# A change to a kernel

A Trainium2 kernel in raw Bass. Each change is traced through the code before it is run; then its result is given, and at the end why.

## The inputs

From the reference program:

~~~python
D_MODEL = 1024
BATCH = 1
SEQ = 256
DEPTH = 1
GRID_W = 64
CTX_LEN = 256
M_HEADS = 8
M_QK_DIM = 64
M_V_DIM = 128
M_QK = M_HEADS * M_QK_DIM
M_V = M_HEADS * M_V_DIM
M_CHUNK = 64
H_HEADS = 8
H_K_DIM = 128
H_V_DIM = 128
H_K = H_HEADS * H_K_DIM
H_V = H_HEADS * H_V_DIM
H_CHUNK = 16
FFN_HIDDEN = 2816
N_MOD = 9
EPS = 1e-6
PROJ_SIZES = (M_QK, M_QK, M_V, M_V, 2 * M_HEADS, 2 * M_HEADS,
              H_K, 2 * H_K, H_V, H_V, D_MODEL, D_MODEL)
DEPTH_2 = 2
D_FF = 2816
NSA_HEADS = 8
NSA_GROUPS = 2
NSA_HPG = NSA_HEADS // NSA_GROUPS
NSA_DH = 64
CMP_BLOCK = 32
CMP_STRIDE = 16
CMP_HIDDEN = 256
SEL_BLOCK = 64
SEL_TOPN = 16
WINDOW = 512
Q_BLOCK = 64
GLA_HEADS = 4
GLA_DK = 128
GLA_DV = 256
GLA_RANK = 16
GLA_TAU = 16.0
GLA_CHUNK = 64
REL_BUCKETS = 32
REL_MAX_DIST = 1024
NEG = -1e30
D_IN = sum(W_IN_SPLITS)
_drawn_inputs = setup_inputs
def setup_inputs(seed=0):
    out = dict(first_inputs(seed))
    for name, value in second_inputs(seed + 1).items():
        if name != "x":
            out[name + "_2"] = value
    return out
def setup_inputs(seed=0):
    import zlib
    import numpy as np
    out = dict(_drawn_inputs(seed))
    spreads = {}
    factors = {'mlstm_norm': 4.247,
     'hgrn_lb_logits': 5.844,
     'hgrn_norm': 2.743,
     'cmp_pos_k_2': 4.309,
     'gla_a_b_2': 2.905,
     'ffn2_norm': 3.015}
    for name, (base, spread) in spreads.items():
        noise = np.random.default_rng([zlib.crc32(name.encode()), seed]).standard_normal(out[name].shape)
        drawn = base * np.exp(spread * noise) if base else spread * noise
        out[name] = jnp.asarray(drawn.astype(out[name].dtype))
    for name, factor in factors.items():
        out[name] = (out[name] * factor).astype(out[name].dtype)
    return out
~~~

## The kernel

This version passes the check below. Parts that the changes do not touch are left out, as marked.

~~~python
import math
import numpy as np
import concourse.bass as bass
from concourse import mybir
from contextlib import ExitStack
F32 = mybir.dt.float32
F32R = mybir.dt.float32r
I32 = mybir.dt.int32
ALU = mybir.AluOpType
ACT = mybir.ActivationFunctionType
AX = mybir.AxisListType
P = 128
D = 1024
KD = D // P
S = 256
ST = S // P
# ... lines 17 to 19 left out
CW = 4
FIRST = 16512
SLOTS = 4
EPS = 1e-6
MODS = ((0, 1), (3, 4), (6, 7), (2, 5), (8,))
MOD_TILES = 14
def build(nc, t, out):
    ctx = ExitStack()
    with ctx:
        def sb(name, shape, dt=F32):
            return ctx.enter_context(nc.sbuf_tensor(name, shape, dt))
        def sem(name):
            return ctx.enter_context(nc.semaphore(name))
        ring = sb("ring", [P, SLOTS, CW, N])
        xT = sb("xT", [P, KD, 2 * S])
        ARENA = 26 * 1024
        arena = sb("arena", [P, ARENA])
        AT_XT = FIRST + 4 * SLOTS * CW * N
        AT_ARENA = AT_XT + 4 * KD * 2 * S
        def parts(name, at, *shape):
            return nc.alloc_sbuf_tensor_at(name, [P, *shape], F32R, offset=at)
        ring_r = parts("ring_parts", FIRST, SLOTS, CW, N)
        xT_r = parts("xT_parts", AT_XT, KD, 2 * S)
        X = sb("X", [P, 2 * ST, D])
# ... lines 44 to 49 left out
        modT = sb("modT", [P, 48, 2])
        normA = sb("normA", [P, 5, KD])
# ... lines 52 to 56 left out
        rstd = sb("rstd", [P, 4])
# ... lines 58 to 74 left out
        xTl = room(13312, KD, 2 * S)
        xTl_r = parts("xT_low_parts", AT_ARENA + 4 * 13312, KD, 2 * S)
        high = parts("ring_high", AT_ARENA + 4 * 17408, SLOTS, CW * N)
        AT_XN = AT_ARENA + 4 * ARENA + 4 * 2 * ST * D
        gh4 = parts("g_high_wide", AT_XN, 2, 2 * S)
        gl4 = parts("g_low_wide", AT_XN + 4 * D, 2, 2 * S)
        gf = room(0, 2, S)
        gh2 = parts("g_high", AT_ARENA + 4 * 1024, 4, S)
        gl2 = parts("g_low", AT_ARENA + 4 * 2048, 4, S)
# ... lines 84 to 93 stand in the diff
        gainB = room(3072, D)
        qm = room(4096, 4, S)
        km = room(5120, 4, 2 * S)
        va = room(17408, 4, H, P + 1)
        om = room(8192, ST, D)
        gmx = X[:, 2:4, :]
# ... lines 100 to 110 left out
        part = room(4096, 4, N)
# ... lines 112 to 145 left out
        gains2 = sb("gains2", [P, 6, KD])
# ... lines 147 to 190 left out
        mix_early = [parts("mix_high0", AT_XN, CW * N), parts("mix_high1", AT_XN + 8 * D, CW * N),
                     parts("mix_high2", AT_ARENA + 4 * 20080, CW * N), parts("mix_high3", AT_ARENA + 4 * 5120, CW * N)]
        mix_late = [parts("mix_high4", AT_ARENA + 4 * 24176, CW * N), mix_early[1],
                    parts("mix_high5", AT_ARENA + 4 * 13928, CW * N), parts("mix_high6", AT_ARENA + 4 * 1536, CW * N)]
        MOVED = (32, 0, 26, 15)
        def mix_high(l, m):
            if l < 0:
                if m < 24:
# ... lines 199 to 204 stand in the diff
        acc, trb, misc = bank[0:4], bank[4:6], bank[6:8]
        side = bank[2:4]
        turn = bank[4:8]
        gla_out = [bank[0], bank[1], bank[4], bank[5]]
# ... lines 209 to 223 left out
        gl4_done = sem("wide_hidden_low")
        g4_read = sem("wide_hidden_read")
# ... lines 226 to 231 stand in the diff
        tr_out = sem("transposed_out")
        sc_done = sem("sc_done")
# ... lines 234 to 239 left out
        mod_kept = sem("modulation_kept")
# ... lines 241 to 243 left out
        mod_done = sem("mod_done")
# ... lines 245 to 248 left out
        rstd_done = sem("rstd_on_diagonal")
        x_turned = sem("normalized_turned")
        x_whole = sem("normalized_whole")
        x_split = sem("normalized_split")
# ... lines 253 to 284 left out
        pre_out = [sem(f"pre_products_out{i}") for i in range(8)]
# ... lines 286 to 303 left out
        mix_low_ready = sem("mixer_low_parts")
# ... lines 305 to 338 left out
        NCH = t["stream"].shape[0]
# ... lines 340 to 364 left out
        QUAD = KD
        def ffn_order(nt):
# ... lines 367 to 369 left out
            for f in range(FT):
                order.append(("up", f))
# ... lines 372 to 379 stand in the diff
        def _(sp):
            for j in range(SLOTS):
                sp.dma_start(ring[:, j], t["stream"][j]).then_inc(loaded[j], 16)
            turns, whole = NCH // SLOTS, (QUAD + MOD_TILES + 2) // SLOTS + 1
            for n in range(SLOTS, SLOTS * whole):
# ... lines 385 to 400 left out
        def _(pe):
            c = Count()
            owed = []
            def mm(o, l, r, start, stop, inc=None):
# ... lines 405 to 407 left out
                elif owed:
                    m.then_inc(owed.pop(), 1)
# ... lines 410 to 434 left out
            def quad_part(q, k, w, inc=None):
                groups = 2 * len(MODS[q])
# ... lines 437 to 439 left out
            def quad_turn(q):
                pe.wait_ge(mod_row, q + 1)
                if q:
                    pe.wait_ge(mod_kept, q)
# ... lines 444 to 447 left out
            def gate_row(n):
                q, g, r = GATE_ROWS[n][:3]
                pe.wait_ge(mod_row, q + 1)
                if n == 0:
                    pe.wait_ge(mod_kept, 3)
# ... lines 453 to 456 left out
                mm(bank[6 + n % 2][:, :], pick[rows_, r, :], modrow[rows_, q % 2, :], True, True, bc_full)
            def modulation():
# ... lines 459 to 464 stand in the diff
                    c.chunk += 1
                quad_turn(0)
            def beside_up(f):
                for s in range(2 if f < MOD_TILES else 0):
# ... lines 469 to 478 left out
                    owed.append(mod_read[s])
                if f in (5, 9):
                    quad_turn((f - 1) // 4)
# ... lines 482 to 505 stand in the diff
                settled()
# ... lines 507 to 510 left out
                def up_tile(j, f):
# ... lines 512 to 523 stand in the diff
                            if nt == 4:
                                x = xT_r[:, k, 0:T]
                                mm(o[:, :], wl, x, k == 0, False)
                                mm(o[:, :], wh, xTl_r[:, k, 0:T], False, False)
                                mm(o[:, :], wh, x, False, k == KD - 1, inc)
                            elif k == 0:
                                mm(o[:, :], wh, xT_r[:, k, :], True, False)
# ... lines 531 to 535 left out
                def down_tile(j, i):
                    low_wait(j)
                    fs = (2 * i, 2 * i + 1)
                    last_chunk = i == FT // 2 - 1
                    pe.wait_ge(gl4_done if nt == 4 else g_done, c.f + fs[last_chunk] + 1)
# ... lines 541 to 691 left out
            def quad(src, between):
                turned = c.tr + 2
                for part_ in range(2):
                    for i in range(4):
# ... lines 696 to 701 left out
                        if i == 0:
                            pe.wait_ge(tr_out, turned - 2 + 2 * part_)
# ... lines 704 to 872 left out
            def group_done():
                owed.append(read[(c.chunk + 1) % SLOTS])
                c.chunk += 2
                c.mix += 2
            def pre_bank():
# ... lines 878 to 898 stand in the diff
                            mm(b[0:rows, 0:span], wh, whole[:, k, 0:span], False, k == KD - 1,
                               pre_full if k == KD - 1 else None)
                    for b, ts_ in ts:
                        for k in range(CW * part, CW * part + CW):
                            wl, wh = mix_weights(k, slice(0, width), True)
                            mm3(b[:, 0:width], whole[:, k, ts_], rest[:, k, ts_], wl, wh, k == 0, k == KD - 1,
                                pre_full if k == KD - 1 else None)
                    if part == 0:
                        owed.append(read[c.chunk % SLOTS])
                        if between:
                            pe.wait_ge(x_split, turned)
                            between()
                group_done()
# ... lines 912 to 943 left out
            def compress_sum(x, m):
                pe.wait_ge(pre_out[m % 8], m // 8 + 1)
# ... lines 946 to 949 left out
            def key_out():
                pe.wait_ge(hid_done, 2 * c.layer - 1)
# ... lines 952 to 956 left out
            def value_out():
                pe.wait_ge(hid_done, 2 * c.layer)
# ... lines 959 to 963 left out
            def far_weights():
                pe.wait_ge(gl_g, 3 * c.layer - 2)
# ... lines 966 to 970 left out
                pe.wait_ge(gl_g, 3 * c.layer - 1)
# ... lines 972 to 978 left out
            def near_weights():
                pe.wait_ge(gl_g, 3 * c.layer)
                b = side_wait()
                for st in range(2):
                    for hh in range(4):
                        for half in range(2):
                            at, ks = 64 * (4 * st + hh), slice(st * P + 64 * half, st * P + 64 * half + 64)
# ... lines 986 to 999 left out
            def attention():
# ... lines 1001 to 1054 left out
                for s in range(H + 1):
# ... lines 1056 to 1061 left out
                    beside(s)
                    if s:
# ... lines 1064 to 1079 stand in the diff
                first = compress(0)
                pre_group(range(4))
                compress_sum(0, first)
                second = compress(1)
                pre_group(range(4))
# ... lines 1085 to 1088 left out
                pe.wait_ge(pre_out[m % 8], m // 8 + 1)
# ... lines 1090 to 1109 left out
                flips(y2, 0)
                flips(y2, 1)
# ... lines 1112 to 1126 stand in the diff
        @block.scalar
        def _(act):
            c = Count()
            def step(ins):
                c.seq += 1
                ins.then_inc(act_seq, 1)
# ... lines 1133 to 1145 stand in the diff
                    act.dma_start(gateB[rows_, 1:3, :], t["adab"][2 * g:2 * g + 2, 0:4 * N]).then_inc(more_consts, 16)
                for g in range(2):
# ... lines 1148 to 1152 left out
                act.dma_start(gains2[:, :, :], t["gains2"]).then_inc(late_consts, 16)
                sqrt_table()
            def beside_up(f):
                if f == 1:
                    lower_bounds()
                for n in (f - 14, f - 13) if f in (14, 16, 18, 20) else ():
                    act.wait_ge(bc_full, n + 1)
                    slot, half, scale = GATE_ROWS[n][3:]
                    act.activation(gateB[:, slot, half * N:(half + 1) * N], bank[6 + n % 2][:, :], ACT.Copy,
# ... lines 1162 to 1168 stand in the diff
                        act.wait_ge(resid, c.resid - 2 * nt + q + 1)
                    elif source == "products":
                        m = c.side - 4 + q
                        act.wait_ge(side_out[m % 2], m // 2 + 1)
                    c.squares += 1
                    if q >= 4:
                        act.wait_ge(squares, c.squares - 4)
                    act.activation(junk[:, q % 4, :], X[:, t_, n * N:(n + 1) * N], ACT.Square, scale=D ** -0.5,
                                   accum_out=ss[:, n, t_:t_ + 1]).then_inc(squares, 1)
                    if n:
                        c.sd += 1
                        act.wait_ge(var_done, c.sd)
                        act.wait_ge(squares, c.squares)
                        act.activation(sd[:, t_:t_ + 1], ss[:, 1, t_:t_ + 1], ACT.Sqrt,
                                       bias=var[:, t_:t_ + 1]).then_inc(sd_done, 1)
                if a_of is None:
# ... lines 1185 to 1200 stand in the diff
                act.wait_ge(loaded[ch % SLOTS], 16 * (ch // SLOTS + 1))
                act.activation(high[:, ch % SLOTS, :],
                               ring[:, ch % SLOTS].rearrange("p a b -> p (a b)"), ACT.Copy).then_inc(high_ready, 1)
# ... lines 1204 to 1219 left out
            def ffn(nt, then_ffn=False, then_mix=None):
# ... lines 1221 to 1240 left out
                def ahead(j):
# ... lines 1242 to 1248 left out
                for j, (what, i) in enumerate(ffn_order(nt)):
# ... lines 1250 to 1263 left out
                    elif what == "up":
# ... lines 1265 to 1268 left out
                        ahead(j)
                    else:
                        ahead(j)
                if nt == 2:
# ... lines 1273 to 1278 stand in the diff
            def mlstm():
                act.dma_start(biasB, t["bT"][0:1, 0:3 * D].to_broadcast([P, 3 * D])).then_inc(bias_in, 16)
# ... lines 1281 to 1288 left out
                step(act.activation(br, br, ACT.Exp, scale=-1.0))
# ... lines 1290 to 1296 stand in the diff
                mix_split(-1, 4)
                act.wait_ge(rows_c, 2)
                act.activation(lfr[:, 0:S], lfr[:, 0:S], ACT.Exp, scale=-1.0).then_inc(em_done, 1)
# ... lines 1300 to 1302 left out
                def exps(h):
# ... lines 1304 to 1306 left out
                    for d in range(2):
                        for n in range(4):
                            lo = P if (n == 1 and d == 0) else 0
                            hi = P if (n == 0 and d == 1) else S
                            ins = act.activation(Pm[d][:, n, lo:hi], trb[1][:, d * S + lo:d * S + hi], ACT.Exp,
                                                 bias=gcol[:, n, 32 * d + h:32 * d + h + 1])
                        ins.then_inc(d_done, 1)
                def head_squares(h):
                    act.wait_ge(h_done, h + 1)
                    for tt in range(2):
                        at = H * tt + h
                        ins = act.activation(hn_junk[:, tt, :], Hm[:, tt, h * P:(h + 1) * P], ACT.Square,
                                             scale=P ** -0.5, accum_out=ssq[:, at:at + 1])
# ... lines 1320 to 1325 left out
                for s in range(H):
# ... lines 1327 to 1336 left out
                    if s == 7:
                        sides(15)
                        act.activation(gmx, gmx, ACT.Sigmoid).then_inc(merge_gate, 1)
                        act.activation(grid_high[:, :, S:2 * S], xT_r[:, :, S:2 * S], ACT.Copy).then_inc(ctx_kept, 1)
# ... lines 1341 to 1347 left out
                act.activation(grid_low[:, :, S:2 * S], xTl_r[:, :, S:2 * S], ACT.Copy).then_inc(ctx_kept, 1)
# ... lines 1349 to 1362 left out
            def hgrn():
# ... lines 1364 to 1367 left out
                def head_squares(hg, tt):
                    act.wait_ge(acc_full, c.acc + 1)
                    for hh in range(4):
                        at = 8 * hg + 4 * tt + hh
                        ins = act.activation(hv_junk[:, hh, :], acc[c.acc % 4][:, hh * P:(hh + 1) * P], ACT.Square,
                                             scale=P ** -0.5, accum_out=ssq[:, at:at + 1])
# ... lines 1374 to 1381 left out
                def query(hg, j):
                    act.wait_ge(acc_full, c.acc + 1)
                    act.activation(qh[:, j, :], acc[c.acc % 4][:, 0:S], ACT.Silu,
                                   bias=bF[:, 8 + 4 * hg + j:9 + 4 * hg + j]).then_inc(evac[c.acc % 4], 1)
# ... lines 1386 to 1391 left out
                for hg in range(2):
# ... lines 1393 to 1399 left out
                    for d in range(2):
                        mix_split(-1, 28 + 8 * hg + 2 * d)
                        for j in range(4):
# ... lines 1403 to 1406 left out
                            act.activation(FX[d][:, :, j, :], b, ACT.Sigmoid,
                                           bias=bF[:, col:col + 1]).then_inc(evac[c.acc % 4], 1)
# ... lines 1409 to 1477 left out
                split(c.block, 0)
# ... lines 1479 to 1485 stand in the diff
                c.pre += 1
            def side_take(*outs):
                act.wait_ge(side_full, c.side + 1)
                b = side[c.side % 2]
                for dst, src, func, scale in outs:
                    ins = act.activation(dst, src(b), func, scale=scale)
                ins.then_inc(side_out[c.side % 2], 1)
                c.side += 1
            def compress_act(x):
# ... lines 1495 to 1497 left out
                act.wait_ge(pre_out[n % 8], n // 8 + 1)
                step(act.activation(e_, e_, ACT.Ln, bias=1.0))
                act.activation(e_, e_, ACT.Exp, scale=-1.0).then_inc(hid_exp, 1)
            def query_take(j):
                pre_take((qhL[:, j, :], lambda b: b[:, 0:S], ACT.Copy, 128 ** -0.5))
            def attention():
# ... lines 1504 to 1510 left out
                def turned(h):
# ... lines 1512 to 1521 left out
                def log_decays():
                    act.wait_ge(gl_a, c.layer)
                    step(act.activation(dec[:, 0, :, :], dec[:, 0, :, :], ACT.Exp, scale=-1.0))
                    act.activation(dec[:, 0, :, :], dec[:, 0, :, :], ACT.Ln, bias=1.0).then_inc(gl_l, 1)
                def decays():
                    for l in range(2):
                        act.wait_ge(gl_d, 3 * c.layer - 2 + l)
                        v = dec[:, l, :, :].rearrange("p h (n a b) -> p (h n) a b", a=2, b=P >> l)
                        act.activation(v[:, :, 1, :], v[:, :, 1, :], ACT.Exp)
                        act.activation(v[:, :, 0, :], v[:, :, 0, :], ACT.Exp, scale=-1.0).then_inc(gl_e, 1)
                    act.wait_ge(gl_d, 3 * c.layer)
# ... lines 1533 to 1537 left out
                def sigmoid_rest(v, done):
# ... lines 1539 to 1541 left out
                    act.activation(v, v, ACT.Exp, scale=-1.0).then_inc(done, 1)
# ... lines 1543 to 1554 left out
                def beside(s):
# ... lines 1556 to 1563 left out
                    elif s == 6:
                        act.wait_ge(rb_done, c.layer)
# ... lines 1566 to 1576 left out
                for s in range(H + 1):
                    if s:
                        turned(s - 1)
                    if s < H:
                        exps(s)
                    beside(s)
                    if s:
# ... lines 1584 to 1593 stand in the diff
                act.dma_start(ab, t["ab"][l]).then_inc(layer_in, 16)
                act.dma_start(gainC, t["ggain"][l:l + 1].to_broadcast([P, D])).then_inc(layer_in, 16)
                mix_split(l, 2)
                mix_split(l, 3)
                c.pre += 2
# ... lines 1599 to 1623 left out
                act.wait_ge(pre_out[n % 8], n // 8 + 1)
# ... lines 1625 to 1628 left out
                for i in range(4):
                    c.glo += 1
                    act.wait_ge(gl_o, c.glo)
                    for hh in range(2):
                        ins = act.activation(gl_junk[:, hh, 0:S], gla_out[i][:, hh * S:(hh + 1) * S], ACT.Square,
                                             scale=S ** -0.5, accum_out=ssq[:, 2 * i + hh:2 * i + hh + 1])
# ... lines 1635 to 1652 left out
                c.side += 4
                c.y += 4
# ... lines 1655 to 1673 stand in the diff
            layer(0)
            layer(1)
            norm(2, "residual")
        @block.vector
        def _(dve):
# ... lines 1679 to 1690 left out
            def quad_keep(q):
                dve.wait_ge(mod_turned, q + 1)
                dve.tensor_copy(modT[:, 16 * q:16 * q + 16, :].rearrange("p (g j) r -> p g j r", j=4),
                                bank[6][:, 0:32].rearrange("p (j g r) -> p g j r", j=4, r=2)).then_inc(mod_kept, 1)
                dve.wait_ge(mod_kept, q + 1)
                for r in range(2 if q < 2 else 1):
                    c.mod += 1
                    dve.scalar_tensor_tensor(out=normA[:, 2 * q + r, :], in0=modT[:, 16 * q + 8:16 * q + 16, r],
                                             scalar=1.0, in1=gains[:, q, :], op0=ALU.add,
                                             op1=ALU.mult).then_inc(mod_done, 1)
                dve.wait_ge(mod_done, c.mod)
            def modulation():
# ... lines 1703 to 1711 stand in the diff
                    lower_bounds()
                if f in (4, 8, 12):
# ... lines 1714 to 1718 left out
            def rstds(nt):
# ... lines 1720 to 1724 left out
                for t_ in range(nt):
                    c.sd += 1
# ... lines 1727 to 1747 stand in the diff
                w = ring[:, slot].rearrange("p a b -> p (a b)")
                dve.tensor_tensor(out=ring_r[:, slot].rearrange("p a b -> p (a b)"), in0=w, in1=high[:, slot, :],
                                  op=ALU.subtract).then_inc(low_ready, 1)
            def mix_low(l, m):
                slot = (mix_chunk[l + 1] + m) % SLOTS
                dve.wait_ge(mix_high_ready, split_before(l, m + 1))
                w = ring[:, slot].rearrange("p a b -> p (a b)")
                dve.tensor_tensor(out=ring_r[:, slot].rearrange("p a b -> p (a b)"), in0=w, in1=mix_high(l, m),
                                  op=ALU.subtract).then_inc(mix_low_ready, 1)
# ... lines 1757 to 1764 left out
            def ffn(nt, update, then_ffn=False, then_mix=None):
# ... lines 1766 to 1769 left out
                def ahead(j):
# ... lines 1771 to 1827 left out
            def gated(slot_of):
                def update(t_, n, src, out_of):
                    cols = slice(n * N, (n + 1) * N)
                    c.turn = 1 - c.turn
                    part = tmp[:, c.turn, :]
# ... lines 1833 to 1841 left out
            def evacuate(dst, fn):
                dve.wait_ge(acc_full, c.acc + 1)
                fn(dst, acc[c.acc % 4]).then_inc(evac[c.acc % 4], 1)
                c.acc += 1
            def mlstm():
# ... lines 1847 to 1980 left out
                to_grid(grid_low, xTl_r).then_inc(permuted, 1)
# ... lines 1982 to 2002 left out
            def hgrn():
# ... lines 2004 to 2016 left out
                def collect(hg, l, d):
                    dve.wait_ge(lv_p[1 - d], 7 * hg + l + d)
                    dve.copy_predicated(Pd, masks[:, 2 * l + d, :].unsqueeze(1).to_broadcast([P, 8, 64]),
                                        bank[4 + d][:, :].rearrange("p (a b) -> p a b", b=64)).then_inc(lv_p[d], 1)
                def diagonal(hg):
# ... lines 2022 to 2024 left out
                    dve.tensor_copy(Pd, bank[6][:, :].rearrange("p (a b) -> p a b", b=64)).then_inc(dg_out, 1)
# ... lines 2026 to 2147 left out
            def residual(update):
# ... lines 2149 to 2164 left out
            def side_give(fn):
                dve.wait_ge(side_full, c.side + 1)
                fn(side[c.side % 2]).then_inc(side_out[c.side % 2], 1)
                c.side += 1
            def one_over_one_plus(v):
                step(dve.tensor_scalar(v, v, 1.0, None, ALU.add))
# ... lines 2171 to 2177 stand in the diff
            def compress_hid(x):
                dve.wait_ge(hid_exp, 2 * c.layer - 1 + x)
                o, e_ = (v[:, 2 * x:2 * x + 2, :] for v in (hid, hid_e))
                dve.tensor_tensor(out=o, in0=o, in1=e_, op=ALU.mult).then_inc(hid_done, 1)
            def attention(l):
# ... lines 2183 to 2199 left out
                def scale(h):
# ... lines 2201 to 2211 left out
                def turned(h):
# ... lines 2213 to 2217 left out
                def sums():
                    dve.wait_ge(gl_l, c.layer)
# ... lines 2220 to 2232 left out
                def operands():
                    for u in range(2):
                        dve.wait_ge(gl_e, 3 * c.layer - 2 + u)
# ... lines 2236 to 2240 left out
                    dve.wait_ge(gl_e, 3 * c.layer)
# ... lines 2242 to 2266 left out
                def beside(s):
# ... lines 2268 to 2281 left out
                    elif s == 4:
                        dve.wait_ge(rb_sig, 2 * c.layer)
# ... lines 2284 to 2292 left out
                for s in range(H + 1):
                    if s < H:
                        maxima(s)
                    if s:
                        turned(s - 1)
                    if s < H:
                        scale(s)
                    beside(s)
# ... lines 2301 to 2309 stand in the diff
                dve.memset(Lb[:, :, 768:800], 0.0).then_inc(pad_set, 1)
                dve.wait_ge(pad_set, l + 1)
                dve.wait_ge(layer_in, LAYER * c.layer)
# ... lines 2313 to 2341 left out
                dve.wait_ge(ga_exp, c.layer)
# ... lines 2343 to 2351 left out
                dve.wait_ge(pre_out[n % 8], n // 8 + 1)
# ... lines 2353 to 2388 left out
                for g in range(2):
                    for t_ in range(2):
                        mix_low(l, 34 + 2 * g + t_)
                        part = merge[:, 2 * g + t_, :]
# ... lines 2393 to 2403 left out
                for n in range(2):
                    if n == 1:
                        low(c.block, 0)
                        low(c.block, 1)
# ... lines 2408 to 2414 stand in the diff
                    pass
                for n in range(2):
                    for t_ in range(2):
                        cols = slice(n * N, (n + 1) * N)
# ... lines 2419 to 2435 stand in the diff
            layer(0)
            layer(1)
# ... lines 2438 to 2440 left out
        def _(gp):
# ... lines 2442 to 2462 left out
            for n in range(2):
                for t_ in range(2):
                    cols = slice(n * N, (n + 1) * N)
                    gp.wait_ge(out_done, 2 * n + t_ + 1)
# ... lines 2467 to 2473 stand in the diff
LAYER = 16 * 5
# ... lines 2475 to 2494 left out
    for cols in col_lists:
# ... lines 2496 to 2498 left out
def kernel(**inputs):
# ... lines 2500 to 2507 left out
    halves = [r(0, N), r(N, 2 * N)]
    def add_quad(w):
        gs = list(groups_of(w, halves))
        for part in range(2):
# ... lines 2512 to 2575 left out
    for n, at in enumerate((I0, I0 + 8, F0, F0 + 8)):
# ... lines 2577 to 2620 left out
~~~

## The check

Each version is built for the chip and then run in the instruction-level simulator with its race detector on. The run must end, and the outputs must be finite and agree with the reference within bounds. A version can fail by a data race, a semaphore race, a deadlock, NaN or inf, wrong values, a read of memory that it has not written, or a refusal by the build. The simulator fills memory that was never written with NaN and refuses most reads of bytes that still belong to an earlier tile. The race detector takes semaphore waits and drains, with what follows from them, as order. Queue order serves between TensorE's matmuls and transposes, except in the row-tile case below; on another engine it does not order a compute instruction's write after an earlier compute instruction's read, whatever the distance. It also counts as data races, when nothing orders them, two engines on one PSUM bank and 32-partition quadrant, reads included; two matmuls from different row tiles of one tiling mode into one bank and quadrant; and two Pool instructions in which different Q7 cores both read or both write the same 16 partitions, the cores being counted from each operand's start partition. A wait on an engine's compute instruction covers its earlier compute instructions. Most reads of SBUF or PSUM bytes last written under another tensor's name are refused, padding included.

## Change 1, to the kernel above

~~~diff
--- before.py
+++ after.py
@@ -84,10 +84,10 @@
         cross = room(3072, 2, 2, S)
         both = room(4096, 2, 2, S)
         sil2 = room(5120, 2, S)
-        def x_low(nt, k, t_, parts=False):
+        def x_low(nt, ks, parts=False):
             if nt == 4:
-                return (xTl_r if parts else xTl)[:, k, t_ * P:(t_ + 1) * P]
-            return (xT_r if parts else xT)[:, k, S + t_ * P:S + (t_ + 1) * P]
+                return (xTl_r if parts else xTl)[:, ks, :]
+            return (xT_r if parts else xT)[:, ks, S:2 * S]
         H = 8
         wg = room(8192, KD, P)
         biasB = room(0, 3 * D)
@@ -199,6 +199,9 @@
                     return first_high[3 if m in (18, 21) else m % 3][:, :]
                 return grid_highs[m % 2 if m < 44 else m % 4][:, :]
             return (mix_late if m >= MOVED[m % 4] else mix_early)[m % 4][:, :]
+        PRE_FIRST, PRE_LAYER = 8, 29
+        def pre_of(n):
+            return n % 8 if n < PRE_FIRST else (n - PRE_FIRST) % PRE_LAYER % 8
         LEVELS = 8
         pair = [ctx.enter_context(nc.psum_tensor(f"pair{i}", [P, 2, N], F32)) for i in range(4)]
         bank = [pair[i // 2][:, i % 2, :] for i in range(8)]
@@ -226,6 +229,7 @@
         f_step = sem("hidden_step")
         consts = sem("consts_loaded")
         more_consts = sem("more_consts_loaded")
+        inputs = sem("inputs_loaded")
         acc_full = sem("acc_full")
         evac = [sem(f"evacuated{i}") for i in range(4)]
         tr_full = sem("transposed")
@@ -372,8 +376,11 @@
                 if f % 2 == 0 and 2 <= f <= FT - 4:
                     order.append(("down", f // 2 - 1))
             return order + [("down", FT // 2 - 2), ("down", FT // 2 - 1)]
-        def norm_bank(nt, t_, h):
-            return bank[4 * h + t_] if nt == 4 else bank[4 + 2 * t_ + h]
+        def norm_bank(nt, u):
+            return bank[u] if nt == 4 else bank[4 + u]
+        def norm_slices(nt, u):
+            return range(u * 4 // nt, (u + 1) * 4 // nt)
+        NORM = {4: KD, 2: KD // 2}
         def up(v, i, per):
             return v if i is None else v + i * per
         @block.sync
@@ -459,6 +466,8 @@
                 pe.wait_ge(consts, FIRST_CONSTS)
                 pe.wait_ge(sc_done, 1)
                 for k in range(KD):
+                    if k == KD - 2:
+                        norm(4, range(0, 4))
                     chunk_wait(c.chunk)
                     quad_part(0, k, ring[:, c.chunk % SLOTS], mod_full if k == KD - 1 else None)
                     owed.append(read[c.chunk % SLOTS])
@@ -482,24 +491,24 @@
                 if f in (13, 15, 17, 19):
                     gate_row(f - 13)
                     gate_row(f - 12)
-            def norm(nt, for_ffn=False):
-                for h in range(2):
-                    for t_ in range(nt):
-                        if h == 0:
-                            pe.wait_ge(rstd_done, c.rstd + t_ + 1)
-                        for j in range(4):
-                            k = 4 * h + j
-                            m = pe.matmul(norm_bank(nt, t_, h)[:, j * P:(j + 1) * P], X[:, t_, k * P:(k + 1) * P],
+            def norm(nt, groups=None):
+                first = groups is None or groups.start == 0
+                for u in groups or range(NORM[nt]):
+                    if u == 6 and groups:
+                        pe.wait_ge(mod_kept, 1)
+                    for k in norm_slices(nt, u):
+                        for t_ in range(nt):
+                            if first and k == 0:
+                                pe.wait_ge(rstd_done, c.rstd + t_ + 1)
+                            at = (k - norm_slices(nt, u).start) * nt * P + t_ * P
+                            m = pe.matmul(norm_bank(nt, u)[:, at:at + P], X[:, t_, k * P:(k + 1) * P],
                                           diag[:, t_, :], start=True, stop=True)
-                            if owed and j == 0:
+                            if owed and t_ == 0:
                                 m.then_inc(owed.pop(), 1)
-                        m.then_inc(x_turned, 1)
-                c.rstd += nt
-                c.turned += 2 * nt
-                if for_ffn:
-                    c.split += 2 * nt
-                else:
-                    pe.wait_ge(x_whole, c.turned)
+                    m.then_inc(x_turned, 1)
+                if first:
+                    c.rstd += nt
+                    c.split += NORM[nt]
             def ffn(nt):
                 block_chunk.append(c.chunk)
                 T = nt * P
@@ -512,12 +521,15 @@
                     low_wait(j)
                     if f >= 2:
                         pe.wait_ge(prod4_done if nt == 4 else both_done, c.f + f - 1)
-                    for q in range(4):
-                        part, half = divmod(q, 2) if f == 0 else divmod(q, 2)[::-1]
+                    steps = [(half, range(KD)) for half in range(2)]
+                    if f == 0:
+                        steps = [(half, norm_slices(nt, u)) for u in range(NORM[nt]) for half in range(2)]
+                    for half, ks in steps:
                         if f == 0 and half == 0:
-                            pe.wait_ge(x_split, c.split - (0 if part else nt))
+                            u = ks.start * nt // 4
+                            pe.wait_ge(x_split, c.split - NORM[nt] + max(u + 1, 2))
                         o = pair[f % 2][:, half, :]
-                        for k in range(4 * part, 4 * part + 4):
+                        for k in ks:
                             wl, wh = weights(j, 2 * k + half, P)
                             last = half == 1 and k == KD - 1
                             inc = (up4_full if nt == 4 else up_full) if last else None
@@ -878,21 +890,23 @@
                 if c.pre >= 8:
                     pe.wait_ge(pre_out[c.pre % 8], c.pre // 8)
                 c.pre += 1
-                return bank[(c.pre - 1) % 8]
+                return bank[pre_of(c.pre - 1)]
             def pre_settled(banks):
-                for r in range(8):
-                    if r in banks:
-                        n = (c.pre - 1 - r) // 8 * 8 + r
-                        pe.wait_ge(pre_out[r], n // 8 + 1)
+                for n in range(c.pre - 8, c.pre):
+                    if pre_of(n) in banks:
+                        pe.wait_ge(pre_out[n % 8], n // 8 + 1)
             def pre_group(features, tokens=(), rows=P, cols=None, width=N, x=None, span=S, turned=None, between=None):
                 whole, rest = x or x_parts
                 fs = [(pre_bank(), j * P if cols is None else cols) for j in features]
                 ts = [(pre_bank(), slice(t_ * P, (t_ + 1) * P)) for t_ in tokens]
                 for part in range(2):
-                    if turned is not None:
-                        pe.wait_ge(x_split, turned - (0 if part else 4))
-                    for b, at in fs:
-                        for k in range(CW * part, CW * part + CW):
+                    halves = [range(CW * part, CW * part + CW)]
+                    if turned is not None and part == 0 and span == S:
+                        halves = [range(0, 2), range(2, 4)]
+                    for ks, (b, at) in [(ks, f) for ks in halves for f in fs]:
+                        if turned is not None and (b, at) == fs[0]:
+                            pe.wait_ge(x_split, turned - (4 if span == S else 8) + (ks.stop // 2 if span == S else ks.stop))
+                        for k in ks:
                             wl, wh = mix_weights(k, slice(at, at + rows), True)
                             mm(b[0:rows, 0:span], wl, whole[:, k, 0:span], k == 0, False)
                             mm(b[0:rows, 0:span], wh, rest[:, k, 0:span], False, False)
@@ -1064,16 +1078,15 @@
                         values(s - 1)
                 c.ns += H
             def layer():
-                norm(2, True)
+                norm(2)
                 ffn(2)
                 mix_chunk.append(c.chunk)
                 c.mix = 0
-                norm(2, True)
-                pe.wait_ge(x_split, c.split)
-                if not c.layer:
+                norm(2)
+                c.layer += 1
+                pre_group(range(4), turned=c.split)
+                if c.layer == 1:
                     bias_toeplitz()
-                c.layer += 1
-                pre_group(range(4))
                 pre_group(range(4))
                 pe.wait_ge(layer_in, LAYER * c.layer)
                 pe.wait_ge(layer_masks, 16)
@@ -1112,15 +1125,15 @@
                 pe.wait_ge(tr_out, c.tr)
                 for n in range(2):
                     side_pair((yT_high, yT_low))
-                norm(2, True)
+                norm(2)
                 ffn(2)
             modulation()
-            norm(4, True)
+            norm(4, range(4, 8))
             ffn(4)
-            norm(4, True)
+            norm(4)
             mlstm()
             hgrn()
-            norm(2, True)
+            norm(2)
             ffn(2)
             layer()
             layer()
@@ -1133,13 +1146,13 @@
                 act.wait_ge(act_seq, c.seq)
             act.dma_start(cT[:, :, :], t["cT"]).then_inc(consts, 16)
             act.dma_start(ident[:, :], t["ident"]).then_inc(consts, 16)
+            act.dma_start(X[:, 0:2, :], t["x"]).then_inc(inputs, 16)
+            act.dma_start(X[:, 2:4, :], t["ctx"]).then_inc(inputs, 16)
             def modulation():
                 act.wait_ge(consts, FIRST_CONSTS)
                 act.wait_ge(zeroed, 1)
                 act.activation(scT[:, :, 0:2], cT[:, :, :], ACT.Silu).then_inc(sc_done, 1)
                 act.dma_start(gains[:, :, :], t["gains"]).then_inc(more_consts, 16)
-                act.dma_start(X[:, 0:2, :], t["x"]).then_inc(more_consts, 16)
-                act.dma_start(X[:, 2:4, :], t["ctx"]).then_inc(more_consts, 16)
                 act.wait_ge(zeroed, 3)
                 for g in range(4):
                     rows_ = slice(32 * g, 32 * g + 2)
@@ -1162,7 +1175,7 @@
                                    scale=scale).then_inc(bc_out, 1)
             def sqrt_table():
                 act.activation(spare[:, :], ident[:, 0:1], ACT.Sqrt)
-            def norm(nt, source, a_of=None, b_of=None, split=0, ahead=None):
+            def norm(nt, source, a_of=None, b_of=None, ahead=None):
                 for q in range(2 * nt):
                     n, t_ = divmod(q, nt)
                     if source == "residual":
@@ -1185,16 +1198,16 @@
                     return
                 if ahead:
                     ahead()
-                for q in range(2 * nt):
-                    h, t_ = divmod(q, nt)
+                for u in range(NORM[nt]):
                     c.turned += 1
                     act.wait_ge(x_turned, c.turned)
-                    a, b = a_of(t_), b_of(t_)
-                    for j in range(4):
-                        k = 4 * h + j
-                        ins = act.activation(x_low(split, k, t_) if split else xT[:, k, t_ * P:(t_ + 1) * P],
-                                             norm_bank(nt, t_, h)[:, j * P:(j + 1) * P], ACT.Identity,
-                                             bias=0.0 if b is None else b[:, k:k + 1], scale=a[:, k:k + 1])
+                    for k in norm_slices(nt, u):
+                        for half in range(nt // 2):
+                            a, b = a_of(2 * half), b_of(2 * half)
+                            cols = slice(half * S, (half + 1) * S)
+                            at = (k - norm_slices(nt, u).start) * nt * P + half * S
+                            ins = act.activation(x_low(nt, k)[:, cols], norm_bank(nt, u)[:, at:at + S], ACT.Identity,
+                                                 bias=0.0 if b is None else b[:, k:k + 1], scale=a[:, k:k + 1])
                     ins.then_inc(x_whole, 1)
             def split(b, j):
                 ch = block_chunk[b] + j
@@ -1273,6 +1286,9 @@
                     c.f += FT
                 c.block += 1
                 c.resid += 2 * nt
+            def first_modulated():
+                split(0, 0)
+                act.wait_ge(mod_done, 2)
             def first_ahead():
                 act.dma_start(wg, t["wg"]).then_inc(wg_in, 16)
                 mix_split(-1, 0)
@@ -1290,7 +1306,7 @@
                 act.activation(br, br, ACT.Ln, bias=1.0).then_inc(rows_b, 1)
                 for j in range(4):
                     act.wait_ge(pre_full, c.pre + 1)
-                    act.activation(km[:, j, :], bank[c.pre % 8][:, :], ACT.Identity,
+                    act.activation(km[:, j, :], bank[pre_of(c.pre)][:, :], ACT.Identity,
                                    bias=bF[:, 4 + j:5 + j]).then_inc(pre_out[c.pre % 8], 1)
                     c.pre += 1
                 c.pre += 4
@@ -1479,7 +1495,7 @@
                 split(c.block, 1)
             def pre_take(*outs):
                 act.wait_ge(pre_full, c.pre + 1)
-                b = bank[c.pre % 8]
+                b = bank[pre_of(c.pre)]
                 for dst, src, func, scale in outs:
                     ins = act.activation(dst, src(b), func, scale=scale)
                 ins.then_inc(pre_out[c.pre % 8], 1)
@@ -1584,10 +1600,10 @@
                         output(s - 1)
                 c.ns += H
             def layer(l):
-                norm(2, "residual", lambda t_: gains2[:, 3 * l, :], lambda t_: None, 2)
+                norm(2, "residual", lambda t_: gains2[:, 3 * l, :], lambda t_: None)
                 c.layer += 1
                 ffn(2, then_mix=l)
-                norm(2, "residual", lambda t_: gains2[:, 3 * l + 1, :], lambda t_: None, 2)
+                norm(2, "residual", lambda t_: gains2[:, 3 * l + 1, :], lambda t_: None)
                 act.dma_start(pos, t["pos"][l]).then_inc(layer_in, 16)
                 act.dma_start(w2c, t["w2c"][l]).then_inc(layer_in, 16)
                 act.dma_start(wa2, t["wa2"][l]).then_inc(layer_in, 16)
@@ -1655,19 +1671,19 @@
                 sqrt_table()
                 split(c.block, 0)
                 split(c.block, 1)
-                norm(2, "products", lambda t_: gains2[:, 3 * l + 2, :], lambda t_: None, 2)
+                norm(2, "products", lambda t_: gains2[:, 3 * l + 2, :], lambda t_: None)
                 ffn(2, l == 0)
             modulation()
-            act.wait_ge(more_consts, MORE_CONSTS)
-            norm(4, "inputs", lambda t_: normA[:, t_ // 2, :], lambda t_: modT[:, 0:8, t_ // 2], 4,
-                 lambda: split(0, 0))
+            act.wait_ge(inputs, 32)
+            norm(4, "inputs", lambda t_: normA[:, t_ // 2, :], lambda t_: modT[:, 0:8, t_ // 2],
+                 first_modulated)
             split(0, 1)
             ffn(4)
-            norm(4, "residual", lambda t_: normA[:, 2 + t_ // 2, :], lambda t_: modT[:, 16:24, t_ // 2], 4,
+            norm(4, "residual", lambda t_: normA[:, 2 + t_ // 2, :], lambda t_: modT[:, 16:24, t_ // 2],
                  first_ahead)
             mlstm()
             hgrn()
-            norm(2, "residual", lambda t_: normA[:, 4, :], lambda t_: modT[:, 32:40, 0], 2)
+            norm(2, "residual", lambda t_: normA[:, 4, :], lambda t_: modT[:, 32:40, 0])
             ffn(2, True)
             norm(2, "residual")
             c.resid += 4
@@ -1703,9 +1719,11 @@
                 dve.memset(scT[:, :, :], 0.0).then_inc(zeroed, 1)
                 dve.memset(gateB[:, 1:3, :], 0.0).then_inc(zeroed, 1)
                 dve.memset(tmp[:, 0, :], 0.0).then_inc(zeroed, 1)
+            def modulation_ready():
                 dve.wait_ge(more_consts, MORE_CONSTS)
                 quad_row(0)
                 quad_keep(0)
+                low(0, 0)
             def beside_up(f):
                 if f == 1:
                     dve.wait_ge(late_consts, LATE_CONSTS)
@@ -1727,21 +1745,20 @@
                     dve.wait_ge(sd_done, c.sd)
                     step(dve.reciprocal(rstd[:, t_:t_ + 1], sd[:, t_:t_ + 1]))
                     yield t_
-            def norm(nt, split=0, ahead=None):
+            def norm(nt, ahead=None):
                 for t_ in rstds(nt):
                     dve.tensor_scalar(diag[:, t_, :], ident[:, :], rstd[:, t_:t_ + 1], None,
                                       ALU.mult).then_inc(rstd_done, 1)
                 if ahead:
                     ahead()
-                for q in range(2 * nt if split else 0):
-                    h, t_ = divmod(q, nt)
-                    ks = slice(4 * h, 4 * h + 4)
-                    dve.wait_ge(x_whole, c.turned + q + 1)
-                    high_, whole = xT_r[:, ks, t_ * P:(t_ + 1) * P], x_low(split, ks, t_)
+                for u in range(NORM[nt]):
+                    ks = slice(norm_slices(nt, u).start, norm_slices(nt, u).stop)
+                    dve.wait_ge(x_whole, c.turned + u + 1)
+                    high_, whole = xT_r[:, ks, 0:nt * P], x_low(nt, ks)
                     step(dve.tensor_copy(high_, whole))
-                    dve.tensor_tensor(out=x_low(split, ks, t_, True), in0=whole, in1=high_,
+                    dve.tensor_tensor(out=x_low(nt, ks, True), in0=whole, in1=high_,
                                       op=ALU.subtract).then_inc(x_split, 1)
-                c.turned += 2 * nt
+                c.turned += NORM[nt]
             def low(b, j):
                 slot = (block_chunk[b] + j) % SLOTS
                 dve.wait_ge(high_ready, b * BLOCK + j + 1)
@@ -2171,7 +2188,7 @@
                 step(dve.reciprocal(v, v))
             def pre_give(fn):
                 dve.wait_ge(pre_full, c.pre + 1)
-                fn(bank[c.pre % 8]).then_inc(pre_out[c.pre % 8], 1)
+                fn(bank[pre_of(c.pre)]).then_inc(pre_out[c.pre % 8], 1)
                 c.pre += 1
             def compress_part(x):
                 pre_give(lambda b: dve.tensor_copy(cmp_part[:, x, :], b[:, 0:S]))
@@ -2301,9 +2318,9 @@
                 c.ns += H
             def layer(l):
                 c.layer += 1
-                norm(2, 2)
+                norm(2)
                 ffn(2, halved, then_mix=l)
-                norm(2, 2)
+                norm(2)
                 if l == 0:
                     bias_toeplitz()
                 dve.memset(KK[:, :, :, 30:32], 0.0)
@@ -2408,7 +2425,7 @@
                     for t_ in range(2):
                         x = X[:, t_, n * N:(n + 1) * N]
                         side_give(lambda b: dve.tensor_tensor(out=x, in0=b[:, :], in1=x, op=ALU.add))
-                norm(2, 2)
+                norm(2)
                 ffn(2, halved, l == 0)
             def block_norm(dst, gain, done):
                 for t_ in rstds(2):
@@ -2419,17 +2436,17 @@
                         dve.scalar_tensor_tensor(out=dst[:, t_, cols], in0=X[:, t_, cols], scalar=rstd[:, t_:t_ + 1],
                                                  in1=gain[:, cols], op0=ALU.mult, op1=ALU.mult).then_inc(done, 1)
             modulation()
-            norm(4, 4, lambda: low(0, 0))
+            norm(4, modulation_ready)
             low(0, 1)
             ffn(4, gated(lambda t_: 0 if t_ < 2 else 3))
-            norm(4, 4, lambda: mix_low(-1, 0))
+            norm(4, lambda: mix_low(-1, 0))
             dve.memset(ones[:, :], 1.0).then_inc(ones_set, 1)
             dve.wait_ge(ones_set, 1)
             mlstm()
             hgrn()
             merge_second()
             residual(gated(lambda t_: 1))
-            norm(2, 2)
+            norm(2)
             ffn(2, gated(lambda t_: 2), True)
             dve.wait_ge(final_in, 16)
             block_norm(X, gateB[:, 1, :], resid)
@@ -2467,7 +2484,7 @@
                     gp.dma_start(out[0, t_ * P:(t_ + 1) * P, cols], xn[:, t_, cols]).then_inc(stored, 16)
             gp.wait_ge(stored, 64)
 FIRST_CONSTS = 16 * 2
-MORE_CONSTS = 16 * 7
+MORE_CONSTS = 16 * 5
 LATE_CONSTS = 16 * 6
 GATE_ROWS = [(3, h, 0, 0, h, 0.5) for h in range(2)] + [(3, h, 1, 3, h, 0.5) for h in range(2)] + \
             [(3, 2 + h, 0, 1, h, 1.0) for h in range(2)] + [(4, h, 0, 2, h, 0.5) for h in range(2)]
~~~

### Trace

1. Hunks in order, without judgement.
- `x_low(nt, ks, ...)` now gives full-width slices of xTl or xT.
- `PRE_FIRST, PRE_LAYER = 8, 29` and `pre_of` remap the banks of the pre products.
- New semaphore `inputs`.
- `norm_bank`, `norm_slices` and `NORM` replace the (t_, h) bank layout.
- PE `modulation` runs `norm(4, range(0, 4))` before chunk 6. PE `norm` goes group by group.
- `up_tile` steps and x_split counts change. `pre_bank`, `pre_settled` and `pre_group` change.
- PE `layer` puts `bias_toeplitz()` after the first pre_group.
- ACT: X loads move to `inputs`; norm evacuates per k; `first_modulated` is added; pre reads use `pre_of`.
- DVE: `modulation_ready` runs inside norm; the split is per group; `pre_give` uses `pre_of`. MORE_CONSTS goes from 7 to 5 DMAs.

2. Shapes. For nt=4, `norm_slices(4, u)` is range(u, u+1), NORM is 8, bank u. Offset `at` is t_*128, so the bank holds 512 tokens of one k. ACT reads `at = half * S`, 0 then 256, with a_of(0) and a_of(2), i.e. rows 0 and 1 of normA in the first norm and rows 2 and 3 in the second. For nt=2, slices are (0,1), (2,3), (4,5), (6,7), NORM is 4, banks 4 to 7, `at` 0/128/256/384, and ACT reads 256 columns for each k. It writes `xT[:, k, S:2*S]`. DVE operands are [P,1,512] or [P,2,256] on both sides. Each matmul writes 128 fp32 columns inside one 2 KiB bank. All are legal.

3. Names. ACT writes xTl or xT, DVE reads those, writes `high_` as xT_r and the remainder as xTl_r or xT_r. PE reads the _r names after x_split. The last writer of those bytes is DVE under the name that PE reads. This closes.

4. Inputs and constants. MORE_CONSTS was 7: gains, x, ctx and four gateB loads. Without x and ctx it is 5, so 80 is reachable. ACT waits `inputs` 32 before the squares. PE reads X only after `rstd_done`, which follows DVE's wait on sd_done, which follows ACT's squares. Does DVE read ident for diag without a wait now that it no longer waits more_consts first? ACT waited `consts` in modulation before any sqrt, and sd_done carries that. Closed.

5. Start-up cycle? PE at k=6 waits rstd_done 1..4. ACT reaches its squares after `consts`, `zeroed` 3 and `inputs`, none of which needs PE. DVE issues the three memsets, then rstds, then `modulation_ready`. PE then does chunks 6 and 7, signals mod_full, and quad_turn(0) waits mod_row 1. DVE's quad_row(0) gives it; quad_keep(0) waits mod_turned, gives mod_kept 1 and mod_done 2; low(0,0) waits high_ready 1. ACT's split(0,0) needs chunk 8 in slot 0, hence read[0] for chunk 4, whose owed increment leaves with a later matmul of chunk 5. ACT then waits mod_done 2, which DVE gives before low. PE's groups 4 to 7 need only mod_kept 1. No cycle.

6. Does a norm matmul collect two increments? `if owed and t_ == 0` takes the owed read; x_turned goes on the last t_, 3 or 1. They are different instructions. The owed read of chunk 5 is thus signalled by group 0.

7. Quad banks against norm banks. quad_part's bank is in left-out lines, but quad_part also runs beside up tiles that occupy pairs 0 and 1, so banks 0 to 3 are unlikely to be its own. Groups 0 to 3 use 0 to 3. Groups 4 and 5 come after quad_turn's wait on mod_row. Group 6 writes bank 6, which quad_keep reads: `pe.wait_ge(mod_kept, 1)` stands before u=6, and group 7 inherits it.

8. Counters. The call for range(0,4) has start 0, adds 4 to c.rstd and 8 to c.split; range(4,8) adds nothing. x_turned, x_whole and x_split all rise 8 per norm(4) and 4 per norm(2). ACT adds one per u, DVE adds NORM. They agree. ACT reads modT and normA after mod_done 2; DVE made both earlier in order.

9. Bank reuse at a norm start. For nt=2 only the first matmul, in bank 4, precedes the wait for rstd_done +2, as bank 4 alone did before. All later banks come after the last rstd. For nt=4 only bank 0 is written before the second wait, where formerly bank 0 was too; banks 1 and 2 now come later, and bank 3 comes after the last rstd wait as before. Exposure does not grow.

10. up_tile at f=0. nt=4, u=0: the wait is c.split-8+max(1,2), i.e. two groups. Those are banks 0 and 1, exactly pair[0], which up now writes. u=1 waits 2, u=4 waits 5, u=7 waits 8. f=1 writes pair[1] after all 8. `u = ks.start * nt // 4`: nt=2, ks.start 6 gives 3, wait c.split. Start is k==0 and stop k==7 in each half's own bank. A bank's accumulation is interleaved only with the other bank. `last` still lands on half 1, k 7, issued last. Closed.

11. pre_of. Layer 0: n=8..36 gives indexes 0..28, same banks as n%8. Layer 1: n=37 gives bank 0 where 37%8 is 5. pre_out keeps n%8. Within a layer, n and n-8 share a bank, so pre_bank's wait still covers reuse. Across layers, n=37 waits for n=29 while bank 0 was last n=32; the whole rest of layer 0 and an FFN, whose up tiles write banks 0 to 3, stand between. The visible readers (km, pre_take, pre_give) all use pre_of. `pre_settled` walks the last eight n with matching numbers. Readers in left-out lines and the count of 29 cannot be checked.

12. pre_group in a layer. turned=c.split, span S: ks (0,1) waits turned-3, (2,3) turned-2, part 1 turned. Group u supplies k 2u and 2u+1, so the data is present. Banks written are 0 to 3 in both layers, while ACT may still read 5 to 7. The remap is what makes this safe in layer 1. For span 512 the waits are turned-4 and turned; the first four groups sit in banks 0 to 3, evacuated before features 0 to 3 write them. A call with `turned` and no features would lose its wait; none is printed. `(b, at) == fs[0]` is true for the first feature; a false match would only add a wait.

13. bias_toeplitz now follows pre_group(range(4)). DVE still does norm, then bias_toeplitz, then the pre takes. Does PE's pre_group need something DVE does after it? It needs pre_out from the mlstm, x_split, and low parts of chunks 0 and 1. ACT's explicit splits after the norm begin at `mix_split(l, 2)`, so 0 and 1 are split in `ffn(2, then_mix=l)`; DVE's `ffn(..., then_mix=l)` has the matching argument. So no wait on a later DVE instruction is printed. Its PSUM banks are left out: banks 0 to 3 hold live products at that point, so it would have to use 4 to 7, which x_split frees in part 1. That is open but nothing printed contradicts it.

14. WAR on xTl and xT. ACT writes after x_turned, and a wait on a PE instruction covers its earlier reads. DVE writes xT_r after x_whole, which follows x_turned. Earlier DVE reads of xTl precede x_split, which PE waited for before those matmuls. Closed.

15. Weighing. No printed line yields a fault. The riskiest new access is the nt=4 up tile writing banks 0 and 1 while norm groups are being evacuated; `max(u + 1, 2)` closes it. Residual risk lies in bias_toeplitz's banks and hidden pre readers. The forecast is a pass.

Verdict before the run: it passes the check (chance of passing: 77 in 100).

### Result

The version passed the check.

## Why change 1 passed

A near version failed with a data race:

~~~text
PsumBankConflict: PSUM bank conflict (core 0): PE WRITE(pair2) and the earlier Activation READ(pair2) both use PSUM bank 5, partitions 0-31, and nothing orders them: the earlier instruction is Activation instruction #1014 and engine PE is only synchronized with Activation instructions through #1012.
Prior Instruction I-15724 : ACT Activation out=[dt.float32@xT_set+1792:[[4096, 128], [1, 256]]] in=[dt.float32@pair2_set+768:[[1024, 128], [1, 256]], 0, dt.float32@gains2_set+35:[[48, 128], [1, 1]], 0] func=ActivationFunctionType.Identity  update:S[normalized_whole]++1
[cut]
~~~

From that version to this one:

~~~diff
--- before.py
+++ after.py
@@ -200,4 +200,7 @@
                 return grid_highs[m % 2 if m < 44 else m % 4][:, :]
             return (mix_late if m >= MOVED[m % 4] else mix_early)[m % 4][:, :]
+        PRE_FIRST, PRE_LAYER = 8, 29
+        def pre_of(n):
+            return n % 8 if n < PRE_FIRST else (n - PRE_FIRST) % PRE_LAYER % 8
         LEVELS = 8
         pair = [ctx.enter_context(nc.psum_tensor(f"pair{i}", [P, 2, N], F32)) for i in range(4)]
@@ -888,10 +891,9 @@
                     pe.wait_ge(pre_out[c.pre % 8], c.pre // 8)
                 c.pre += 1
-                return bank[(c.pre - 1) % 8]
+                return bank[pre_of(c.pre - 1)]
             def pre_settled(banks):
-                for r in range(8):
-                    if r in banks:
-                        n = (c.pre - 1 - r) // 8 * 8 + r
-                        pe.wait_ge(pre_out[r], n // 8 + 1)
+                for n in range(c.pre - 8, c.pre):
+                    if pre_of(n) in banks:
+                        pe.wait_ge(pre_out[n % 8], n // 8 + 1)
             def pre_group(features, tokens=(), rows=P, cols=None, width=N, x=None, span=S, turned=None, between=None):
                 whole, rest = x or x_parts
@@ -1305,5 +1307,5 @@
                 for j in range(4):
                     act.wait_ge(pre_full, c.pre + 1)
-                    act.activation(km[:, j, :], bank[c.pre % 8][:, :], ACT.Identity,
+                    act.activation(km[:, j, :], bank[pre_of(c.pre)][:, :], ACT.Identity,
                                    bias=bF[:, 4 + j:5 + j]).then_inc(pre_out[c.pre % 8], 1)
                     c.pre += 1
@@ -1494,5 +1496,5 @@
             def pre_take(*outs):
                 act.wait_ge(pre_full, c.pre + 1)
-                b = bank[c.pre % 8]
+                b = bank[pre_of(c.pre)]
                 for dst, src, func, scale in outs:
                     ins = act.activation(dst, src(b), func, scale=scale)
@@ -2187,5 +2189,5 @@
             def pre_give(fn):
                 dve.wait_ge(pre_full, c.pre + 1)
-                fn(bank[c.pre % 8]).then_inc(pre_out[c.pre % 8], 1)
+                fn(bank[pre_of(c.pre)]).then_inc(pre_out[c.pre % 8], 1)
                 c.pre += 1
             def compress_part(x):
~~~

The narrow place is the start of layer 1's mixer. `pre_group(range(4), turned=c.split)` lets its first matmul go after `turned - 3`, when only norm group 0 (bank 4) has certainly been evacuated. ACT may still be reading groups 1 to 3 in banks 5, 6 and 7.

`pre_of` keeps the products away from them. With `PRE_FIRST, PRE_LAYER = 8, 29`, layer 1 begins at n=37, and (37-8)%29%8 is 0, so the four features use banks 0 to 3. The next four take banks 4 to 7 after part 1 has waited for `turned`.

The near version returns `bank[(c.pre - 1) % 8]`. 37%8 is 5, so its first product goes to bank 5. The message fits: the ACT read at `pair2_set+768` is the second half of bank 5. `gains2_set+35` is row 4, column 3, which is `3 * l + 1` with l=1, and `xT_set+1792` is k=3. That is group 1 of layer 1's second norm. The PE write is not printed, but the two versions differ only in the banks of the pre products, so it is one of them, likely the first.

The rule, from the check and the message, is that two engines on one bank and quadrant need order. The Trainium skill's PSUM page says that two such accesses at the same time raise a hardware error.

The trace in hindsight. The forecast was right. Step 12 decided it: the first group writes banks 0 to 3 while ACT may still read 5 to 7, and the remap makes that safe in layer 1; step 11 gives n=37 and bank 5 without it.



Step 7's "unlikely to be its own" about quad_part's bank is a guess. Step 13 rests on left-out lines for the banks of `bias_toeplitz` and for where chunks 0 and 1 are split, and step 11 leaves the 29 and the hidden readers open. The pass settles these for the simulator. The near message agrees with 29, though a start at bank 2, 3 or 4 would also reach bank 5.

To carry over. When a consumer is released after only part of a producer's PSUM groups, list the banks still being read and compute the consumer's bank in each layer. A rotating count that is not a multiple of the bank count shifts it from one layer to the next.
